# A change to a kernel

A Trainium2 kernel in raw Bass. Each change is traced through the code before it is run; then its result is given, and at the end why.

## The inputs

From the reference program:

~~~python
D_MODEL = 1024
BATCH = 1
SEQ = 1024
DEPTH = 2
DEC_BATCH = 8
DEC_SEQ = 4
PAST_LEN = 2048
PAGE_SIZE = 128
D_MIX = D_MODEL
D_A = D_MIX // 2
HEAD_A = 64
N_HEADS_A = D_A // HEAD_A
LORA_W = 64
LORA_A = 64
LORA_G = 128
D_A_PROJ = 3 * D_A + LORA_W + LORA_A + LORA_G
SPLITS_A = (D_A, 2 * D_A, 3 * D_A, 3 * D_A + LORA_W, 3 * D_A + LORA_W + LORA_A)
D_B = D_MIX - D_A
S5_GROUP = 16
N_GROUPS_B = D_B // S5_GROUP
S5_STATE = 64
D_IN_AB = D_A_PROJ + D_B
HEAD_C = 128
HALF_C = HEAD_C // 2
N_HEADS_C = D_MIX // HEAD_C
SCALE_C = HALF_C ** -0.5
Q_BLOCK = 128
D_FF = 4 * D_MODEL
RMS_EPS = 1e-6
GN_EPS = 64e-5
DECAY_SCALE = math.exp(-0.5)
LAMBDA_INIT = 0.8 - 0.6 * math.exp(-0.3 * 1)
NEG_INF = -1e30
F32 = jnp.float32
kernel_name = 'hybrid_rwkv7_s5_diffattn_decoder_step'
~~~

The reference program's inputs, by name, type and shape:

~~~text
x_prompt: float32 [1, 1024, 1024]
x_sample: float32 [8, 4, 1024]
state_shift: float32 [8, 1792]
state_wkv: float32 [8, 8, 64, 64]
state_ssm_re: float32 [8, 32, 64]
state_ssm_im: float32 [8, 32, 64]
cache_k: float32 [160, 128, 8, 128]
cache_v: float32 [160, 128, 8, 128]
page_table: int32 [8, 16]
c_prompt: float32 [1, 1024]
c_sample: float32 [8, 1024]
norm_mix: float32 [2, 1024]
norm_mlp: float32 [2, 1024]
norm_f: float32 [1024]
w_ada: float32 [2, 1024, 6144]
b_ada: float32 [2, 6144]
w_out: float32 [2, 1024, 1024]
w_up: float32 [2, 1024, 4096]
w_down: float32 [2, 4096, 1024]
w_in_ab: float32 [1024, 2304]
rwkv_mu: float32 [1792]
rwkv_w0: float32 [512]
rwkv_w_up: float32 [64, 512]
rwkv_a0: float32 [512]
rwkv_a_up: float32 [64, 512]
rwkv_g_up: float32 [128, 512]
rwkv_k_k: float32 [512]
rwkv_k_a: float32 [512]
rwkv_r_k: float32 [8, 64]
rwkv_lnx_w: float32 [512]
rwkv_lnx_b: float32 [512]
s5_lam_re: float32 [32, 64]
s5_lam_im: float32 [32, 64]
s5_log_dt: float32 [32]
s5_b_re: float32 [32, 64, 16]
s5_b_im: float32 [32, 64, 16]
s5_c_re: float32 [32, 16, 64]
s5_c_im: float32 [32, 16, 64]
s5_d: float32 [32, 16]
s5_w_glu: float32 [512, 512]
s5_b_glu: float32 [512]
diff_w_qkv: float32 [1024, 3072]
diff_lq1: float32 [64]
diff_lk1: float32 [64]
diff_lq2: float32 [64]
diff_lk2: float32 [64]
diff_subln: float32 [128]
~~~

## The kernel

This version passes the check below. Parts that the changes do not touch are left out, as marked.

~~~python
import math
from contextlib import ExitStack
import numpy as np
import concourse.bass as bass
from concourse import mybir
F32 = mybir.dt.float32
I32 = mybir.dt.int32
ALU = mybir.AluOpType
ACT = mybir.ActivationFunctionType
AX = mybir.AxisListType
P = 128
D = 1024
KT = D // P
TP, NB, TS = 1024, 8, 4
NS = NB * TS
T = TP + NS
CH = T // 3
CHUNKS = [(i * CH, (i + 1) * CH) for i in range(3)]
TILES = [(i * P, P) for i in range(TP // P)] + [(TP, NS)]
N_PAIR = 4
ZT = 14
C64 = 64
N_G, G_CH, S_ST = 32, 16, 64
L8 = 8
NC8 = TP // L8
H_C, PAGE, N_PAGES, N_POOL = 8, 128, 16, 160
EPS, GN_EPS = 1e-6, 64e-5
DECAY = math.exp(-0.5)
LAM0 = 0.8 - 0.6 * math.exp(-0.3)
NEG = -1e30
TWO_PI_HI = 6.28125
TWO_PI_LO = 2 * math.pi - TWO_PI_HI
ROUND = 1.5 * 2.0 ** 23
PI_IN = 3.1415925
VEC = {}
# ... lines 36 to 39 left out
N_VEC = sum(n for _, n in VEC.values())
SH_M, SC_M, G_M, SH_F, SC_F, G_F = range(0, 48, 8)
AT_ADA, AT_IN = 0, 48
AT_PAIRS = AT_IN + 1
AT_U = AT_PAIRS + 2 * N_PAIR
AT_GLU = AT_U + 2
AT_OUT = [AT_GLU + 1, None]
AT_MLP = [AT_OUT[0] + 4, None]
AT_QKV = AT_MLP[0] + 32
AT_OUT[1] = AT_QKV + 12
AT_MLP[1] = AT_OUT[1] + 4
N_ITEMS = AT_MLP[1] + 32
def weight_stream(w):
    def dense(src, k0, c0, n):
        return [[(src[k0:k0 + 1024, :], c0 + i * 256, 256)] for i in range(n)]
    def mlp(layer):
        return [x for q in range(4)
                for x in dense(w["w_up"][layer], 0, q * 1024, 4) + dense(w["w_down"][layer], q * 1024, 0, 4)]
# ... lines 58 to 64 left out
    items += dense(w["diff_w_qkv"], 0, 0, 12)
    items += dense(w["w_out"][1], 0, 0, 4) + mlp(1)
    assert len(items) == N_ITEMS
    return items
KIND = {step: kind for kind, steps in {
    "start": "step masks consts cond_sig silu vecs_turned cond_turned condT lam_dots lam_exps xin_turned xin_copied "
             "mod_copied mod_turned mod_biased zb_zero",
    "norm": "squares squares_used std h_ready",
    "tile": "set_done set_free relu x_mid x_part x_ready hidden mixed weights_used zb_ready zb_used",
    "mix_in": "lora_ready sg_ready lw_sig a_ready g_ready kk_sq rk_prod lx e_lx e_l e_nl kk_norm gn_std s0_turned s0_copied "
              "sfin_turned sout_ready gn_sq mix_ready",
    "chunk": "tm_turned tm_ready grams gram_masked d2 d2_copied d4 d4_copied d8 d8_copied f4p f_level level_p1 "
             "level_copied level_p2 akkv m_ready rhs_ready xy xy_copied zq zq_copied tt tt_ready rw_free o_sample "
# ... lines 78 to 88 left out
class Ledger:
    def __init__(self, nc, ctx, known):
        self.nc, self.ctx, self.known = nc, ctx, known
        self.sems, self.count, self.at = {}, {}, {}
    def sem(self, name):
        if name not in self.sems:
            self.sems[name] = self.ctx.enter_context(self.nc.semaphore(name))
        return self.sems[name]
    def sig(self, engine, *steps, by=1):
        name = f"{engine}_{KIND.get(steps[0][0], steps[0][0])}"
        self.count[name] = self.count.get(name, 0) + by
        for step in steps:
            self.at[step] = (name, self.count[name])
        return self.sem(name), by
    def when(self, *step):
        if self.known is None:
            return self.sem("first_build"), 1
        name, value = self.known[step]
        return self.sem(name), value
    def own(self, engine, step):
        name = f"{engine}_{KIND.get(step[0], step[0])}"
        return self.sem(name), self.count[name]
class Region:
    def __init__(self, buf, size):
        self.buf, self.size, self.at = buf, size, 0
    def take(self, *shape, parts=P):
        n = int(np.prod(shape))
        assert self.at + n <= self.size, (self.at, n, self.size)
        ap = self.buf[0:parts, self.at:self.at + n]
        self.at += n
        if len(shape) == 1:
            return ap
        names = " ".join(f"d{i}" for i in range(len(shape)))
        return ap.rearrange(f"p ({names}) -> p {names}", **{f"d{i}": s for i, s in enumerate(shape)})
def mid(ap, n):
    return ap.unsqueeze(1).to_broadcast([ap.shape[0], n, ap.shape[1]])
def rep(ap, n):
    return ap.unsqueeze(len(ap.shape)).to_broadcast(list(ap.shape) + [n])
def smp(ap):
    return ap[:, TP:T].rearrange("p (b q) -> p b q", q=TS)
# ... lines 129 to 132 left out
GROUPS = [(g, [(2 * g * P, P), (2 * g * P + P, P)], P) for g in range(4)] + [(4, [(TP, NS)], NS)]
class Memory:
    def __init__(self, nc, ctx):
        def sb(name, shape, dt=F32):
            return ctx.enter_context(nc.sbuf_tensor(name, shape, dt))
        def tiles(buf):
            return buf[:, 0:KT * T].rearrange("p (k t) -> p k t", t=T)
        self.xbuf, self.hbuf, self.mbuf = (sb(n, [P, KT * T]) for n in ("xbuf", "hbuf", "mbuf"))
        self.xT, self.hT, self.mT = tiles(self.xbuf), tiles(self.hbuf), tiles(self.mbuf)
        self.ring = sb("ring", [P, 4, 2048])
        WORK = 15900
# ... lines 144 to 149 left out
        self.modT = sb("modT", [P, 2, 48, 9])
        self.gain = sb("gain", [P, 2, 2, KT, 9])
        self.condT = sb("condT", [P, KT, 9])
# ... lines 153 to 156 left out
        self.banks = ctx.enter_context(nc.psum_tensor("banks", [P, 8, 512], F32))
        self.spill = nc.dram_tensor("x_spill", (P, KT * T), F32, kind="Internal").ap()
        h = self.hbuf
        self.vrows = h[:, 7100:7228]
        self.brows, self.crows, self.csig = h[0:96, 0:P], h[0:9, 1024:2048], h[0:9, 6000:7024]
        self.srows = h[0:8, 2048:2048 + ZT * P]
        self.lrows = h[0:1, 4096:4352]
        self.modrow = h[0:9, 4608:4864]
        self.sq = work[:, 0:2 * T].rearrange("p (i t) -> p i t", i=2)
        self.rstd = work[:, 2 * T:3 * T]
        r = Region(work, WORK)
        self.zb = r.take(1025 + 40)
        chunkwise = Region(work[:, 8:8 + 1024], 1024)
        self.XY, self.ZTt, self.QTt = chunkwise.take(2, 2, 2, C64), chunkwise.take(2, P), chunkwise.take(2, P)
# ... lines 171 to 212 left out
        self.CYr, self.q1, self.q2 = r.take(8, G_CH), r.take(8, G_CH), r.take(8, G_CH)
        self.ETx, self.Tm = r.take(8, P), r.take(8, P)
        self.Yq = self.ETx
        self.Yqs = r.take(4, P, parts=NB)
        r = Region(self.mbuf[:, 4 * T:8 * T], 4 * T)
        self.ETy, self.G1, self.G2, self.q3 = (r.take(8, P) for _ in range(4))
        self.qT, self.kT, self.oT = self.mT, self.xT, self.hT
        r = Region(work, WORK)
        self.V = r.take(9, D)
        self.Pp = r.take(2, 2, D)
        self.PTp = r.take(8, P)
        self.kout = self.Pp.rearrange("p a b d -> p (a b) d")
        self.st = r.take(2, 16)
        self.kTs = r.take(KT, NS)
        self.sq2 = self.Pp.rearrange("p a b d -> p (a b d)")[:, 0:T]
        self.r2 = self.Pp.rearrange("p a b d -> p (a b d)")[:, T:3 * T].rearrange("p (i t) -> p i t", i=2)
        self.qTs, self.nmask, self.csel = r.take(KT, NS), r.take(15, 4), r.take(NS)
        r = Region(self.xbuf, KT * T)
        self.KTp = r.take(2, KT, P)
        self.Ps = r.take(2048 + NS, parts=64)
        self.PTs = r.take(17, NS)
        self.Os = r.take(D, parts=NS)
# ... lines 235 to 241 left out
    def mask(self, i, n=P):
        return self.msk4[:, i, :] if n == NS else self.msk[:, i, :]
    def vec(self, name, i=0):
        r = VEC[name][0] + i
        return self.vecT[:, r:r + 1]
    def slot(self, n):
        return self.ring[:, n % 4, :]
    def wblock(self, n, width=256, at=0):
        return self.slot(n)[:, at:at + 8 * width].rearrange("p (k m) -> p k m", k=8)
    def page(self, n):
        return self.ring[:, (n % 8) // 2, (n % 2) * 1024:(n % 2) * 1024 + 1024]
def decoder_step(nc, a, o, known):
    with ExitStack() as ctx:
        led = Ledger(nc, ctx, known)
        m = Memory(nc, ctx)
        block = ctx.enter_context(nc.Block())
        sync_program(nc, block, led, m, a, o)
        gpsimd_program(nc, block, led, m, a, o)
        tensor_program(nc, block, led, m)
        vector_program(nc, block, led, m)
        scalar_program(nc, block, led, m)
        return led.at
def sync_program(nc, block, led, m, a, o):
    sig, when = led.sig, led.when
    @block.sync
    def _(sp):
        def load(dst, src, step):
            sp.dma_start(dst, src).then_inc(*sig("dma", step, by=16))
# ... lines 270 to 285 left out
        def weights(first, last):
            for n in range(first, last):
                if n >= 4:
                    sp.wait_ge(*when("weights_used", n - 4))
                if n == AT_OUT[1]:
                    sp.wait_ge(*when("pages_done"))
# ... lines 292 to 312 left out
        for b in range(NB):
            for kind, cache in enumerate(("cache_k", "cache_v")):
                for p in range(N_PAGES):
                    n = (b * 2 + kind) * N_PAGES + p
                    if n < 8:
                        sp.wait_ge(*when("weights_used", AT_OUT[1] - 4 + n // 2))
                    else:
                        sp.wait_ge(*when("page_used", n - 8))
# ... lines 321 to 327 left out
def gpsimd_program(nc, block, led, m, a, o):
    sig, when = led.sig, led.when
    @block.gpsimd
    def _(pool):
        def do(ins, *steps):
            steps = steps or (("step",),)
            ins.then_inc(*sig("pool", *steps))
            pool.wait_ge(*led.own("pool", steps[0]))
        def sel(ap, op, base, pattern, cm, fill=0.0):
            do(nc.gpsimd.affine_select(out=ap, in_=ap, compare_op=op, fill=fill, base=base,
                                       pattern=pattern, channel_multiplier=cm))
        def dma(dst, src, step):
            pool.dma_start(dst, src).then_inc(*sig("pooldma", step, by=16))
# ... lines 341 to 347 left out
        def block_diagonal(ap, n):
            blocks = ap.shape[1] // n
            v = ap.rearrange("p (b c) -> p b c", c=n)
            sel(v, ALU.is_ge, 0, [[-n, blocks], [0, n]], 1)
            sel(v, ALU.is_ge, n - 1, [[n, blocks], [0, n]], -1)
# ... lines 353 to 420 left out
            def rows(t):
                return t[0, t0:t0 + n].rearrange("t h d -> t (h d)")
            def srows(t):
                return t.rearrange("b q h d -> (b q) (h d)")
            pool.wait_ge(*when("v_rows", i))
            dma(rows(o["p_v"]) if i < 8 else srows(o["s_v"]), m.V[0:n, i, :], ("out",))
        for i, (t0, n) in enumerate(TILES):
            pool.wait_ge(*when("k_rows", i))
            dst = o["p_k"][0, t0:t0 + n].rearrange("t h d -> t (h d)") if i < 8 else \
                o["s_k"].rearrange("b q h d -> (b q) (h d)")
            pool.dma_start(dst, m.kout[0:n, i % 4, :]).then_inc(*sig(f"kout{i % 4}", ("k_out", i), by=16))
        for i, (t0, n) in enumerate(TILES):
            pool.wait_ge(*when("y_rows", i))
# ... lines 434 to 439 left out
        pool.wait_ge(*when("out"))
        pool.wait_ge(*when("s5_out"))
def tensor_program(nc, block, led, m):
    sig, when = led.sig, led.when
    banks = m.banks
    @block.tensor
    def _(pe):
        def mm(out, lhsT, rhs, start=True, stop=True):
            return nc.tensor.matmul(out, lhsT, rhs, start=start, stop=stop)
        def tr(out, in_):
            k = in_.shape[0]
            return nc.tensor.transpose(out, in_, m.ident[0:k, 0:k])
        n_tile = [0]
        def ptile(lhs, rhs, kts=KT, used=None):
            n = n_tile[0]
            n_tile[0] += 1
            if n >= 2:
                pe.wait_ge(*when("set_free", n - 2))
            for k in range(kts):
                for c, (t0, t1) in enumerate(CHUNKS):
                    last = mm(banks[:, 3 * (n % 2) + c, 0:CH], lhs(k), rhs(k)[:, t0:t1], k == 0, k == kts - 1)
            last.then_inc(*sig("pe", ("set_done", n), *([("weights_used", used)] if used is not None else [])))
        def dense_tiles(n0, items, src):
            for n in range(n0, n0 + items):
                pe.wait_ge(*when("weights_in", n))
                for half in range(2):
                    w = m.wblock(n)[:, :, half * P:half * P + P]
                    ptile(lambda k: w[:, k, :], lambda k: src[:, k, :], used=n if half else None)
# ... lines 468 to 478 left out
        for i, (t0, n) in enumerate(TILES):
            pe.wait_ge(*when("xin", i))
            for half in range(2):
# ... lines 482 to 486 left out
                last.then_inc(*sig("pe", ("xin_turned", i, half)))
        pe.wait_ge(*when("condT"))
        pe.wait_ge(*when("lam_exps"))
        mm(banks[:, 4, 0:2], m.mean1[0:1, :], m.lam[0:1, 2:4])
        for n in range(AT_ADA, AT_IN):
            pe.wait_ge(*when("weights_in", n))
            if n >= 2:
                pe.wait_ge(*when("mod_copied", n - 2))
            for k in range(KT):
                last = mm(banks[0:9, n % 2, 0:256], m.condT[:, k, :], m.wblock(n)[:, k, :], k == 0, k == KT - 1)
            last.then_inc(*sig("pe", ("weights_used", n)))
            pe.wait_ge(*when("mod_copied", n))
            if n >= 1:
                pe.wait_ge(*when("mod_biased", n - 1))
            for h in range(2):
                last = tr(banks[:, 3, h * 16:h * 16 + 9], m.modrow[:, h * P:h * P + P])
            last.then_inc(*sig("pe", ("mod_turned", n)))
        def norm_sums(tag):
            for k in range(KT):
                pe.wait_ge(*when("squares", tag, k))
                for c, (t0, t1) in enumerate(CHUNKS):
                    last = mm(banks[:, c, 0:CH], m.mean1[:, :], m.sq[:, k % 2, t0:t1], k == 0, k == KT - 1)
                last.then_inc(*sig("pe", ("squares_used", tag, k)))
        def free_banks():
            for n in (n_tile[0] - 2, n_tile[0] - 1):
                if n >= 0:
                    pe.wait_ge(*when("set_free", n))
# ... lines 514 to 556 left out
        for half in range(2):
            n = AT_U + half
            pe.wait_ge(*when("weights_in", n))
            for q in range(12):
# ... lines 561 to 567 left out
                for k in range(KT):
                    last = mm(out, m.hT[:, k, cols], m.wblock(n)[:, k, :], k == 0, k == KT - 1)
                last.then_inc(*sig("pe", ("u_done", i), *([("weights_used", n)] if q == 11 else [])))
        pe.wait_ge(*when("s5_in"))
        pe.wait_ge(*when("d_rows"))
# ... lines 573 to 589 left out
        for ft in range(4):
            w = m.slot(AT_GLU).rearrange("p (k c) -> p k c", k=4)
            ptile(lambda k: w[:, k, ft * P:ft * P + P], lambda k: m.yT[:, k, :], kts=4,
                  used=AT_GLU if ft == 3 else None)
        def out_and_mlp(layer):
            pe.wait_ge(*when("mixed", layer))
            dense_tiles(AT_OUT[layer], 4, m.mT if layer == 0 else m.oT)
            free_banks()
            norm_sums((layer, 1))
            pe.wait_ge(*when("h_ready", layer, 1))
            for q in range(4):
                dense_tiles(AT_MLP[layer] + 8 * q, 4, m.hT)
                pe.wait_ge(*when("hidden", layer, q))
                dense_tiles(AT_MLP[layer] + 8 * q + 4, 4, m.mT)
            free_banks()
# ... lines 605 to 608 left out
        for n in range(AT_QKV + 8, AT_QKV + 12):
            pe.wait_ge(*when("weights_in", n))
            for i, (t0, cnt) in enumerate(TILES):
# ... lines 612 to 614 left out
                for k in range(KT):
                    last = mm(banks[0:cnt, 6 + e % 2, 0:256], m.hT[:, k, t0:t0 + cnt], m.wblock(n)[:, k, :],
                              k == 0, k == KT - 1)
                last.then_inc(*sig("pe", ("v_done", e), *([("weights_used", n)] if i == 8 else [])))
        free_banks()
        for i, (t0, cnt) in enumerate(TILES):
# ... lines 621 to 625 left out
                last.then_inc(*sig("pe", ("k_turned", i, half)))
        for half in range(2):
            pe.wait_ge(*when("k_copied", 8, half))
        for e in (34, 35):
            pe.wait_ge(*when("v_copied", e))
        steps = [(h, i) for h in range(H_C) for i in range(8)]
        def scores(s):
            h, i = steps[s]
            if s:
                pe.wait_ge(*when("scores_free", s - 1))
            for c in range(2):
                cs = slice(64 * c, 64 * c + 64)
                for k0 in range(0, (i + 1) * P, 512):
                    k1 = min(k0 + 512, (i + 1) * P)
                    last = mm(banks[:, 2 * c + k0 // 512, 0:k1 - k0], m.qT[cs, h, i * P:i * P + P], m.kT[cs, h, k0:k1])
            last.then_inc(*sig("pe", ("scores", s)))
        def values(s):
            h, i = steps[s]
            pe.wait_ge(*when("probs", s))
            for b0 in range(0, i + 1, 4):
                bank = 4 + b0 // 4
                if s:
                    pe.wait_ge(*when("pt_copied", s - 1))
                for kb in range(b0, min(b0 + 4, i + 1)):
                    last = tr(banks[:, bank, (kb % 4) * P:(kb % 4) * P + P], m.Pp[:, s % 2, 0, kb * P:kb * P + P])
            last.then_inc(*sig("pe", ("pt_turned", s)))
            pe.wait_ge(*when("pt_copied", s))
            if s >= 2:
                pe.wait_ge(*when("o_copied", s - 2))
            for kb in range(i + 1):
                last = mm(banks[:, 6 + s % 2, 0:P], m.V[:, kb, h * P:h * P + P], m.PTp[:, kb, :], kb == 0, kb == i)
            last.then_inc(*sig("pe", ("o_done", s)))
        scores(0)
        for s in range(len(steps)):
            if s + 1 < len(steps):
                scores(s + 1)
            values(s)
        tensor_sample_attention(pe, led, m, mm, tr)
        pe.wait_ge(*when("oT_done"))
        for h in range(H_C):
            pe.wait_ge(*when("o_sq", h))
            ptile(lambda k: m.mean1[:, :], lambda k: m.sq2, kts=1)
        out_and_mlp(1)
# ... lines 669 to 677 left out
def tensor_rwkv_group(pe, led, m, mm, tr, j, g, tl, n):
    sig, when = led.sig, led.when
    banks = m.banks
    nt, sample = len(tl), n == NS
    units = [(t, h) for t in range(nt) for h in range(2)]
    Dd, Dt, FF, FT, PW, TM, XY, KR = m.Dd, m.Dt, m.FF, m.FT, m.PW, m.TM, m.XY, m.KR
    def cell(bank, i, rows=n, cols=n):
        return banks[0:rows, bank, i * P:i * P + cols]
    if g:
# ... lines 687 to 691 left out
    for h in range(2):
        hs = slice(64 * h, 64 * h + 64)
        for t, (t0, _) in enumerate(tl):
            both = KR[hs, :, t0:t0 + n]
            def two(bank):
                return banks[0:n, bank, t * 256:t * 256 + 256].rearrange("p (i t) -> p i t", i=2)[:, :, 0:n]
            mm(two(2 + h), m.Kf[hs, t0:t0 + n], both)
# ... lines 699 to 705 left out
        last = mm(cell(1, i), Dd[0:n, i, 0:n], Dt[0:n, i, 0:n])
# ... lines 707 to 709 left out
        last = mm(cell(7, i), PW[0:n, 0, i, 0:n], FF[0:n, i, 0:n])
# ... lines 711 to 736 left out
        last = mm(banks[0:n, 4, u * C64:u * C64 + C64], m.AKK[0:n, u, 0:n], TM[0:n, t, 2, h * C64:h * C64 + C64])
# ... lines 738 to 741 left out
        last = mm(cell(5, 2 * t + h, n, P), FF[0:n, 2 * t + h, 0:n], m.RHS[0:n, t, h, :, :])
    last.then_inc(*sig("pe", ("xy", j, g)))
    pe.wait_ge(*when("xy_copied", j, g))
    for t in range(nt):
        def both_heads(bank):
            return banks[:, bank, 0:256].rearrange("p (h t) -> p h t", h=2)[:, :, 0:n]
        us = slice(2 * t, 2 * t + 2)
        mm(both_heads(t), XY[0:n, t, 0, :, :], m.ARB[0:n, us, 0:n])
        mm(both_heads(2 + t), TM[0:n, t, 2, :], m.ARK[0:n, us, 0:n], True, False)
        last = mm(both_heads(2 + t), XY[0:n, t, 1, :, :], m.ARB[0:n, us, 0:n], False, True)
# ... lines 752 to 776 left out
        for half in range(2):
# ... lines 778 to 789 left out
    sig, when = led.sig, led.when
    banks = m.banks
# ... lines 792 to 799 left out
        last = tr(banks[:, gg // 2, c0 + 136:c0 + 144], m.UsA[:, g, 0:8, :].rearrange("p j n -> p (j n)"))
# ... lines 801 to 808 left out
        last = tr(banks[:, 6 + gg // 4, (gg % 4) * P:(gg % 4) * P + P], m.ABx[:, gg, :, :].rearrange("p j n -> p (j n)"))
# ... lines 810 to 812 left out
        last = tr(banks[:, 6 + gg // 4, (gg % 4) * P:(gg % 4) * P + P], m.ABy[:, gg, :, :].rearrange("p j n -> p (j n)"))
# ... lines 814 to 819 left out
        last = mm(banks[:, 4 + gg // 2, c0:c0 + 144], m.ETy[:, gg, :], m.UT[:, gg, :])
# ... lines 821 to 830 left out
        last = mm(outs, m.h0[:, 0, :, g], carry, False, True)
# ... lines 832 to 842 left out
    sig, when = led.sig, led.when
    banks = m.banks
    pe.wait_ge(*when("o_copied", 63))
    pe.wait_ge(*when("o_copied", 62))
    def turn_page(b, p):
        n = b * 2 * N_PAGES + p
        e = b * N_PAGES + p
        pe.wait_ge(*when("page_in", n))
        for half in range(2):
            if e:
                pe.wait_ge(*when("page_copied", e - 1, half))
            for q in range(4):
                h = half * 4 + q
                last = tr(banks[:, 4 + half, q * P:q * P + P], m.page(n)[:, h * P:h * P + P])
            last.then_inc(*sig("pe", ("page_turned", e, half), *([("page_used", n)] if half else [])))
# ... lines 858 to 863 left out
        def qh(h):
            return m.qpad[:, b % 2, h * 64:h * 64 + 64]
# ... lines 866 to 905 left out
def vector_program(nc, block, led, m):
    sig, when = led.sig, led.when
    banks, v = m.banks, nc.vector
    vec, mask = m.vec, m.mask
    @block.vector
    def _(ve):
        def do(ins, *steps):
            steps = steps or (("step",),)
            ins.then_inc(*sig("vector", *steps))
            ve.wait_ge(*led.own("vector", steps[0]))
        def tt(out, x, y, op, *steps):
            do(v.tensor_tensor(out, x, y, op), *steps)
        def ts(out, x, s1, o1, s2=None, o2=None, steps=()):
            do(v.tensor_scalar(out, x, s1, None, o1) if o2 is None else v.tensor_scalar(out, x, s1, s2, o1, o2), *steps)
        def stt(out, x, s, y, o1, o2, *steps):
            do(v.scalar_tensor_tensor(out=out, in0=x, scalar=s, in1=y, op0=o1, op1=o2), *steps)
        def cp(out, x, *steps):
            do(v.tensor_copy(out, x), *steps)
        def red(out, x, op, *steps):
            do(v.tensor_reduce(out, x, AX.X, op), *steps)
        n_tile = [0]
        def next_set():
            n = n_tile[0]
            n_tile[0] += 1
            return n, 3 * (n % 2)
        V_ = dict(ve=ve, do=do, tt=tt, ts=ts, stt=stt, cp=cp, red=red)
# ... lines 932 to 946 left out
        for i in range(2):
            q, k = m.lrows[:, 128 * i:128 * i + 64], m.lrows[:, 128 * i + 64:128 * i + 128]
            tt(q, q, k, ALU.mult)
            red(m.lam[0:1, i:i + 1], q, ALU.add, *([("lam_dots",)] if i else []))
        for n in range(48):
            layer, s = n // 24, (n % 24) * 2
            ve.wait_ge(*when("mod_turned", n))
            tt(m.modT[:, layer, s:s + 2, :], banks[:, 3, 0:32].rearrange("p (m b) -> p m b", b=16)[:, :, 0:9],
               rep(m.bT[:, layer * 48 + s:layer * 48 + s + 2], 9), ALU.add, ("mod_biased", n))
        cp(m.lam[:, 4:6], banks[:, 4, 0:2])
        tt(m.lam[:, 6:7], m.lam[:, 4:5], m.lam[:, 5:6], ALU.subtract)
        ts(m.lam[:, 6:7], m.lam[:, 6:7], -float(D), ALU.mult, -LAM0, ALU.add)
        for layer in range(2):
            for w, (sc, nm) in enumerate(((SC_M, "norm_mix"), (SC_F, "norm_mlp"))):
# ... lines 961 to 964 left out
        def norm(layer, w):
            ve.wait_ge(*when("std", (layer, w)))
            do(v.reciprocal(m.rstd, m.rstd))
            for k in range(KT):
                h, x = m.hT[:, k, :], m.xT[:, k, :]
                last = [("h_ready", layer, w)] if k == KT - 1 else []
                if layer == 2:
                    stt(h, x, vec("norm_f", k), m.rstd, ALU.mult, ALU.mult, *last)
                    continue
                G, sh = m.gain[:, layer, w, k, :], m.modT[:, layer, (SH_M, SH_F)[w] + k, :]
                stt(h[:, 0:TP], x[:, 0:TP], G[:, 0:1], m.rstd[:, 0:TP], ALU.mult, ALU.mult)
                ts(h[:, 0:TP], h[:, 0:TP], sh[:, 0:1], ALU.add)
                tt(smp(h), smp(x), smp(m.rstd), ALU.mult)
                tt(smp(h), smp(h), rep(G[:, 1:9], TS), ALU.mult)
                tt(smp(h), smp(h), rep(sh[:, 1:9], TS), ALU.add, *last)
# ... lines 980 to 985 left out
        def shifted(dst, zi, n):
            mu = vec("rwkv_mu", zi)
            z, zp = m.zb[:, 1:1 + TP], m.zb[:, 0:TP]
            s = m.zb[:, 1025:1065].rearrange("p (b q) -> p b q", q=5)
            ve.wait_ge(*when("zb_ready", n))
            tt(dst[:, 0:TP], zp, z, ALU.subtract)
            stt(dst[:, 0:TP], dst[:, 0:TP], mu, z, ALU.mult, ALU.add)
            tt(smp(dst), s[:, :, 0:4], s[:, :, 1:5], ALU.subtract)
            stt(smp(dst), smp(dst), mu, s[:, :, 1:5], ALU.mult, ALU.add, ("zb_used", n))
        shifted(m.lora, 12, next_set()[0])
        shifted(m.sgd, 13, next_set()[0])
        for j in range(N_PAIR):
# ... lines 998 to 1005 left out
            KK = KR[:, 0, :]
# ... lines 1007 to 1033 left out
            def ch(ap):
                return ap[:, 0:TP].rearrange("p (c t) -> p c t", t=C64)
# ... lines 1036 to 1089 left out
        def out_and_mlp(layer):
            ve.wait_ge(*when("x_back", layer))
            residual(layer, G_M, 8, ("x_mid", layer))
            norm(layer, 1)
            for q in range(4):
                for k in range(8):
                    n, s = next_set()
                    ve.wait_ge(*when("relu", n))
                    tt(m.mT[:, k, :], m.mT[:, k, :], m.mT[:, k, :], ALU.mult, *([("hidden", layer, q)] if k == 7 else []))
                residual(layer, G_F, 8, ("x_ready", layer + 1) if q == 3 else ("x_part", layer, q))
        out_and_mlp(0)
        norm(1, 0)
        for _ in range(16):
            next_set()
        for h in range(H_C):
            for i in range(8):
                s = h * 8 + i
                nk = (i + 1) * P
                P0, P1, st = m.Pp[:, s % 2, 0, 0:nk], m.Pp[:, s % 2, 1, 0:nk], m.st[:, s % 2, :]
                ve.wait_ge(*when("scores", s))
                for c in range(2):
                    diag = banks[:, 2 * c + i // 4, (i % 4) * P:(i % 4) * P + P]
                    tt(diag, diag, mask(CAUSAL), ALU.add)
                    row = banks[:, 2 * c:2 * c + 2, :].rearrange("p b k -> p (b k)")[:, 0:nk]
                    red(st[:, c:c + 1], row, ALU.max)
                ts(st[:, 2:4], st[:, 0:2], -1.0, ALU.mult, steps=[("row_max", s)])
                ve.wait_ge(*when("scores_free", s))
                do(v.reciprocal(st[:, 6:8], st[:, 4:6]))
                tt(st[:, 8:9], st[:, 7:8], m.lam[:, 6:7], ALU.mult)
                ts(P0, P0, st[:, 6:7], ALU.mult)
                stt(P0, P1, st[:, 8:9], P0, ALU.mult, ALU.add, ("probs", s))
        vector_sample_attention(nc, led, m, V_)
        ts(m.ss[:, 0:1], vec("diff_subln"), 1.0 - LAM0, ALU.mult)
        for h in range(H_C):
            next_set()
            ve.wait_ge(*when("o_std", h))
            do(v.reciprocal(m.r2[:, h % 2, :], m.r2[:, h % 2, :]))
# ... lines 1127 to 1130 left out
def vector_rwkv_group(nc, led, m, V_, j, g, tl, n):
    when = led.when
    ve, do, tt, ts, stt, cp = (V_[x] for x in ("ve", "do", "tt", "ts", "stt", "cp"))
    banks, mask, ident = m.banks, m.mask, m.ident
# ... lines 1135 to 1139 left out
    for h in range(2):
        def gram(bank, i):
            return banks[0:n, bank, 0:nt * 256].rearrange("p (t i c) -> p t i c", i=2, c=P)[:, :, i, 0:n]
        us = slice(h, k, 2)
# ... lines 1144 to 1151 left out
    F = FF[0:n, 0:k, 0:n]
    ts(F, Dt[0:n, 0:k, 0:n], -1.0, ALU.mult)
    tt(F, F, mid(ident[0:n, 0:n], k), ALU.add, ("gram_masked", j, g))
    def cells(bank):
        return banks[0:n, bank, 0:k * P].rearrange("p (u t) -> p u t", t=P)[:, :, 0:n]
    ve.wait_ge(*when("d2", j, g))
# ... lines 1158 to 1192 left out
    TT, SBD, QO, WC = m.TT, m.SBD, m.QO, m.WC
# ... lines 1194 to 1211 left out
    for half in range(2):
# ... lines 1213 to 1225 left out
def vector_s5(nc, led, m, V_):
    when = led.when
    ve, do, tt, ts, stt, cp = (V_[x] for x in ("ve", "do", "tt", "ts", "stt", "cp"))
    banks, v = m.banks, nc.vector
    A, S, M = ALU.add, ALU.subtract, ALU.mult
# ... lines 1231 to 1256 left out
    def cmul(xr, xi, yr, yi, outr, outi, t1, t2):
        tt(t1, xr, yr, M)
        tt(t2, xi, yi, M)
        tt(t1, t1, t2, S)
        tt(t2, xr, yi, M)
        tt(outi, xi, yr, M)
        tt(outi, outi, t2, A)
        cp(outr, t1)
# ... lines 1265 to 1324 left out
        def power(xo, yo, xi, yi):
            tt(xo, xi, ar, M)
            tt(m.q1, yi, ai, M)
            tt(m.q2, xi, ai, M)
            tt(xo, xo, m.q1, S)
            tt(yo, yi, ar, M)
            tt(yo, yo, m.q2, A)
# ... lines 1332 to 1365 left out
        for half in range(2):
# ... lines 1367 to 1369 left out
        for half in range(2):
# ... lines 1371 to 1373 left out
        for half in range(4):
# ... lines 1375 to 1401 left out
    when = led.when
    ve, do, tt, ts, stt, cp, red = (V_[x] for x in ("ve", "do", "tt", "ts", "stt", "cp", "red"))
    banks, v, ident = m.banks, nc.vector, m.ident
# ... lines 1405 to 1423 left out
    def qpad(b):
        if b >= 2:
            ve.wait_ge(*when("page_scored", (b - 2) * N_PAGES + 15))
        pad = m.qpad[:, b % 2, :].rearrange("p (h s) -> p h s", s=72)
        for c in range(2):
            cs = slice(64 * c, 64 * c + 64)
            cp(pad[cs, :, 4 * c:4 * c + 4], m.qTs[cs, :, b * 4:b * 4 + 4], *([("qpad", b)] if c else []))
# ... lines 1431 to 1467 left out
def scalar_program(nc, block, led, m):
    sig, when = led.sig, led.when
    banks, vec = m.banks, m.vec
    @block.scalar
    def _(ac):
        def do(ins, *steps):
            steps = steps or (("step",),)
            ins.then_inc(*sig("scalar", *steps))
            ac.wait_ge(*led.own("scalar", steps[0]))
        def act(out, x, f, *steps, bias=0.0, scale=1.0, accum=None):
            kw = {"accum_out": accum} if accum is not None else {}
            do(nc.scalar.activation(out, x, f, bias=bias, scale=scale, **kw), *steps)
        def cp(out, x, *steps):
            do(nc.scalar.copy(out, x), *steps)
        n_tile = [0]
        def next_set():
            n = n_tile[0]
            n_tile[0] += 1
            return n, 3 * (n % 2)
# ... lines 1487 to 1490 left out
                ac.wait_ge(*when("xin_turned", i, half))
                cp(m.xT[:, 4 * half:4 * half + 4, t0:t0 + n],
                   banks[:, 6 + half, :].rearrange("p (q t) -> p q t", q=4)[:, :, 0:n], ("xin_copied", i, half),
                   *([("xin_used", i)] + ([("x_ready", 0)] if i == 8 else []) if half else []))
        ac.wait_ge(*when("lam_dots"))
        act(m.lam[0:1, 2:4], m.lam[0:1, 0:2], ACT.Exp, ("lam_exps",))
        for n in range(48):
            ac.wait_ge(*when("weights_used", n))
            if n:
                ac.wait_ge(*when("mod_turned", n - 1))
            cp(m.modrow, banks[0:9, n % 2, 0:256], ("mod_copied", n))
        def squares(layer, w):
            for k in range(KT):
                if k >= 2:
                    ac.wait_ge(*when("squares_used", (layer, w), k - 2))
                act(m.sq[:, k % 2, :], m.xT[:, k, :], ACT.Square, ("squares", (layer, w), k))
            ac.wait_ge(*when("squares_used", (layer, w), KT - 1))
            for c, (t0, t1) in enumerate(CHUNKS):
                act(m.rstd[:, t0:t1], banks[:, c, 0:CH], ACT.Sqrt, *([("std", (layer, w))] if c == 2 else []),
                    bias=m.eps[:, 0:1])
        squares(0, 0)
        def roots(dst, step, **kw):
            n, s = next_set()
            ac.wait_ge(*when("set_done", n))
            for c, (t0, t1) in enumerate(CHUNKS):
                act(dst[:, t0:t1], banks[:, s + c, 0:CH], ACT.Sqrt, *([step, ("set_free", n)] if c == 2 else []), **kw)
        last_z = [None]
        def z_rows(zi):
            n, s = next_set()
            ac.wait_ge(*when("set_done", n))
            if last_z[0] is None:
                ac.wait_ge(*when("zb_zero"))
            else:
                ac.wait_ge(*when("zb_used", last_z[0]))
# ... lines 1525 to 1570 left out
        for i, (bank, cnt) in enumerate(((0, 512), (1, 512), (2, 512), (3, 256))):
# ... lines 1572 to 1627 left out
        def out_and_mlp(layer):
            for _ in range(8):
                next_set()
            ac.wait_ge(*when("x_mid", layer))
            squares(layer, 1)
            for q in range(4):
                for k in range(8):
                    n, s = next_set()
                    ac.wait_ge(*when("set_done", n))
                    for c, (t0, t1) in enumerate(CHUNKS):
                        act(m.mT[:, k, t0:t1], banks[:, s + c, 0:CH], ACT.Relu,
                            *([("relu", n), ("set_free", n)] if c == 2 else []))
                for _ in range(8):
                    next_set()
            ac.wait_ge(*when("x_ready", layer + 1))
# ... lines 1643 to 1649 left out
            for c, (t0, t1) in enumerate(CHUNKS):
                steps = [("set_free", n)] + ([("qk_ready",)] if i == 15 else []) if c == 2 else []
                if i < 8:
                    act(m.qT[:, i, t0:t1], banks[:, s + c, 0:CH], ACT.Copy, *steps, scale=0.125)
                else:
                    cp(m.kT[:, i - 8, t0:t1], banks[:, s + c, 0:CH], *steps)
        cp(m.kTs, m.kT[:, :, TP:T])
        cp(m.qTs, m.qT[:, :, TP:T], ("qs_saved",))
        ac.wait_ge(*when("s5_out"))
        for e in range(36):
            i, t0, cnt = e % 9, *TILES[e % 9]
            c0 = (e // 9) * 256
            ac.wait_ge(*when("v_done", e))
            cp(m.V[0:cnt, i, c0:c0 + 256], banks[0:cnt, 6 + e % 2, 0:256], ("v_copied", e),
               *([("v_rows", i)] if e >= 27 else []))
# ... lines 1665 to 1667 left out
                if i >= 4 and half == 0:
                    ac.wait_ge(*when("k_out", i - 4))
                cp(m.kout[0:cnt, i % 4, half * 512:half * 512 + 512], banks[0:cnt, half, :], ("k_copied", i, half),
                   *([("k_rows", i)] if half else []))
        for i in range(5, 9):
            ac.wait_ge(*when("k_out", i))
        for s in range(64):
            h, i = s // 8, s % 8
            nk = (i + 1) * P
            st = m.st[:, s % 2, :]
            def finish(s):
                h, i = s // 8, s % 8
                ac.wait_ge(*when("pt_turned", s))
                for b0 in range(0, i + 1, 4):
                    b1 = min(b0 + 4, i + 1)
                    cp(m.PTp[:, b0:b1, :], banks[:, 4 + b0 // 4, 0:(b1 - b0) * P].rearrange("p (b q) -> p b q", q=P),
                       *([("pt_copied", s)] if b1 == i + 1 else []))
                ac.wait_ge(*when("o_done", s))
                cp(m.oT[:, h, i * P:i * P + P], banks[:, 6 + s % 2, 0:P], ("o_copied", s))
            ac.wait_ge(*when("row_max", s))
            if s >= 2:
                ac.wait_ge(*when("pt_turned", s - 2))
            for c in range(2):
                row = banks[:, 2 * c:2 * c + 2, :].rearrange("p b k -> p (b k)")[:, 0:nk]
                act(m.Pp[:, s % 2, c, 0:nk], row, ACT.Exp, *([("scores_free", s)] if c else []),
                    bias=st[:, 2 + c:3 + c], accum=st[:, 4 + c:5 + c])
            if s:
                finish(s - 1)
        finish(63)
        scalar_sample_attention(nc, ac, led, m, act, cp)
        ac.wait_ge(*when("oT_done"))
        for h in range(H_C):
            act(m.sq2, m.oT[:, h, :], ACT.Square, ("o_sq", h))
            if h >= 2:
                ac.wait_ge(*when("o_normed", h - 2))
# ... lines 1703 to 1705 left out
        for i, (t0, cnt) in enumerate(TILES):
            for half in range(2):
# ... lines 1708 to 1710 left out
                cp(m.yrow[0:cnt, i % 2, half * 512:half * 512 + 512], banks[0:cnt, 6 + half, :],
                   ("y_row_copied", i, half), *([("y_rows", i)] if half else []))
def scalar_sample_attention(nc, ac, led, m, act, cp):
    when = led.when
    banks = m.banks
    for b in range(NB):
        for p in range(N_PAGES):
            e = b * N_PAGES + p
            ac.wait_ge(*when("page_turned", e, 0))
            if e >= 2:
                ac.wait_ge(*when("page_scored", e - 2))
            cp(m.KTp[:, p % 2, 0:4, :], banks[:, 4, :].rearrange("p (h k) -> p h k", h=4), ("page_copied", e, 0))
        ac.wait_ge(*when("s_max", b))
        ss = m.ss[0:64, :]
        if b:
            ac.wait_ge(*when("pts_done", b - 1))
        act(m.Ps[:, 0:2048], banks[0:64, 0:4, :].rearrange("p b k -> p (b k)"), ACT.Exp, bias=ss[:, 3:4],
            accum=ss[:, 4:5])
        act(m.Ps[:, 2048:2048 + NS], m.Sn, ACT.Exp, ("s_exp", b), bias=ss[:, 3:4], accum=ss[:, 5:6])
_OUTS = [("y_prompt", (1, 1024, 1024)), ("y_sample", (8, 4, 1024)), ("p_shift", (1, 1792)), ("p_wkv", (1, 8, 64, 64)),
# ... lines 1731 to 1733 left out
def kernel(**inputs):
# ... lines 1735 to 1737 left out
    def build(known):
        nc = bacc.Bacc("TRN2", target_bir_lowering=False, num_devices=1)
        a = {k[3:]: nc.dram_tensor(k, v.shape, mybir.dt.from_np(v.dtype), kind="ExternalInput").ap()
             for k, v in arrays.items()}
        o = {n: nc.dram_tensor(f"out_{n}", s, F32, kind="ExternalOutput").ap() for n, s in _OUTS}
        return nc, decoder_step(nc, a, o, known)
# ... lines 1744 to 1748 left out
~~~

## The check

Each version is built for the chip and then run in the instruction-level simulator with its race detector on. The run must end, and the outputs must be finite and agree with the reference within bounds. A version can fail by a data race, a semaphore race, a deadlock, NaN or inf, wrong values, a read of memory that it has not written, or a refusal by the build. The simulator fills memory that was never written with NaN and refuses most reads of bytes that still belong to an earlier tile.

## Change 1, to the kernel above

~~~diff
--- before.py
+++ after.py
@@ -68,7 +68,7 @@
     return items
 KIND = {step: kind for kind, steps in {
     "start": "step masks consts cond_sig silu vecs_turned cond_turned condT lam_dots lam_exps xin_turned xin_copied "
-             "mod_copied mod_turned mod_biased zb_zero",
+             "mod_sums mod_biased zb_zero",
     "norm": "squares squares_used std h_ready",
     "tile": "set_done set_free relu x_mid x_part x_ready hidden mixed weights_used zb_ready zb_used",
     "mix_in": "lora_ready sg_ready lw_sig a_ready g_ready kk_sq rk_prod lx e_lx e_l e_nl kk_norm gn_std s0_turned s0_copied "
@@ -161,7 +161,6 @@
         self.brows, self.crows, self.csig = h[0:96, 0:P], h[0:9, 1024:2048], h[0:9, 6000:7024]
         self.srows = h[0:8, 2048:2048 + ZT * P]
         self.lrows = h[0:1, 4096:4352]
-        self.modrow = h[0:9, 4608:4864]
         self.sq = work[:, 0:2 * T].rearrange("p (i t) -> p i t", i=2)
         self.rstd = work[:, 2 * T:3 * T]
         r = Region(work, WORK)
@@ -216,16 +215,17 @@
         self.Yqs = r.take(4, P, parts=NB)
         r = Region(self.mbuf[:, 4 * T:8 * T], 4 * T)
         self.ETy, self.G1, self.G2, self.q3 = (r.take(8, P) for _ in range(4))
-        self.qT, self.kT, self.oT = self.mT, self.xT, self.hT
+        self.qT, self.kT = self.mT, self.xT
+        self.oT = self.qT
         r = Region(work, WORK)
         self.V = r.take(9, D)
-        self.Pp = r.take(2, 2, D)
         self.PTp = r.take(8, P)
-        self.kout = self.Pp.rearrange("p a b d -> p (a b) d")
-        self.st = r.take(2, 16)
+        self.Pp = self.hbuf[:, 0:6 * D].rearrange("p (a b d) -> p a b d", a=3, b=2)
+        self.kout = self.hbuf[:, 0:4 * D].rearrange("p (a d) -> p a d", a=4)
+        self.st = r.take(3, 16)
         self.kTs = r.take(KT, NS)
-        self.sq2 = self.Pp.rearrange("p a b d -> p (a b d)")[:, 0:T]
-        self.r2 = self.Pp.rearrange("p a b d -> p (a b d)")[:, T:3 * T].rearrange("p (i t) -> p i t", i=2)
+        self.sq2 = self.hbuf[:, 0:T]
+        self.r2 = self.hbuf[:, T:3 * T].rearrange("p (i t) -> p i t", i=2)
         self.qTs, self.nmask, self.csel = r.take(KT, NS), r.take(15, 4), r.take(NS)
         r = Region(self.xbuf, KT * T)
         self.KTp = r.take(2, KT, P)
@@ -491,16 +491,12 @@
         for n in range(AT_ADA, AT_IN):
             pe.wait_ge(*when("weights_in", n))
             if n >= 2:
-                pe.wait_ge(*when("mod_copied", n - 2))
-            for k in range(KT):
-                last = mm(banks[0:9, n % 2, 0:256], m.condT[:, k, :], m.wblock(n)[:, k, :], k == 0, k == KT - 1)
-            last.then_inc(*sig("pe", ("weights_used", n)))
-            pe.wait_ge(*when("mod_copied", n))
-            if n >= 1:
-                pe.wait_ge(*when("mod_biased", n - 1))
-            for h in range(2):
-                last = tr(banks[:, 3, h * 16:h * 16 + 9], m.modrow[:, h * P:h * P + P])
-            last.then_inc(*sig("pe", ("mod_turned", n)))
+                pe.wait_ge(*when("mod_biased", n - 2))
+            for half in range(2):
+                for k in range(KT):
+                    last = mm(banks[:, n % 2, half * 16:half * 16 + 9], m.wblock(n)[:, k, half * P:half * P + P],
+                              m.condT[:, k, :], k == 0, k == KT - 1)
+            last.then_inc(*sig("pe", ("mod_sums", n), ("weights_used", n)))
         def norm_sums(tag):
             for k in range(KT):
                 pe.wait_ge(*when("squares", tag, k))
@@ -593,7 +589,7 @@
                   used=AT_GLU if ft == 3 else None)
         def out_and_mlp(layer):
             pe.wait_ge(*when("mixed", layer))
-            dense_tiles(AT_OUT[layer], 4, m.mT if layer == 0 else m.oT)
+            dense_tiles(AT_OUT[layer], 4, m.mT)
             free_banks()
             norm_sums((layer, 1))
             pe.wait_ge(*when("h_ready", layer, 1))
@@ -629,37 +625,35 @@
         for e in (34, 35):
             pe.wait_ge(*when("v_copied", e))
         steps = [(h, i) for h in range(H_C) for i in range(8)]
-        def scores(s):
-            h, i = steps[s]
-            if s:
-                pe.wait_ge(*when("scores_free", s - 1))
+        for s in range(len(steps) + 2):
             for c in range(2):
-                cs = slice(64 * c, 64 * c + 64)
-                for k0 in range(0, (i + 1) * P, 512):
-                    k1 = min(k0 + 512, (i + 1) * P)
-                    last = mm(banks[:, 2 * c + k0 // 512, 0:k1 - k0], m.qT[cs, h, i * P:i * P + P], m.kT[cs, h, k0:k1])
-            last.then_inc(*sig("pe", ("scores", s)))
-        def values(s):
-            h, i = steps[s]
-            pe.wait_ge(*when("probs", s))
-            for b0 in range(0, i + 1, 4):
-                bank = 4 + b0 // 4
-                if s:
-                    pe.wait_ge(*when("pt_copied", s - 1))
-                for kb in range(b0, min(b0 + 4, i + 1)):
-                    last = tr(banks[:, bank, (kb % 4) * P:(kb % 4) * P + P], m.Pp[:, s % 2, 0, kb * P:kb * P + P])
-            last.then_inc(*sig("pe", ("pt_turned", s)))
-            pe.wait_ge(*when("pt_copied", s))
-            if s >= 2:
-                pe.wait_ge(*when("o_copied", s - 2))
-            for kb in range(i + 1):
-                last = mm(banks[:, 6 + s % 2, 0:P], m.V[:, kb, h * P:h * P + P], m.PTp[:, kb, :], kb == 0, kb == i)
-            last.then_inc(*sig("pe", ("o_done", s)))
-        scores(0)
-        for s in range(len(steps)):
-            if s + 1 < len(steps):
-                scores(s + 1)
-            values(s)
+                if s < len(steps):
+                    h, i = steps[s]
+                    cs = slice(64 * c, 64 * c + 64)
+                    if s:
+                        pe.wait_ge(*when("scores_free", s - 1, c))
+                    for k0 in range(0, (i + 1) * P, 512):
+                        k1 = min(k0 + 512, (i + 1) * P)
+                        last = mm(banks[:, 2 * c + k0 // 512, 0:k1 - k0], m.qT[cs, h, i * P:i * P + P], m.kT[cs, h, k0:k1])
+                    last.then_inc(*sig("pe", ("scores", s, c)))
+                if s < 2:
+                    continue
+                h, i = steps[s - 2]
+                if c == 0:
+                    pe.wait_ge(*when("probs", s - 2))
+                    if s >= 3:
+                        pe.wait_ge(*when("pt_copied", s - 3))
+                    for kb in range(i + 1):
+                        last = tr(banks[:, 4 + kb // 4, (kb % 4) * P:(kb % 4) * P + P],
+                                  m.Pp[:, (s - 2) % 3, 0, kb * P:kb * P + P])
+                    last.then_inc(*sig("pe", ("pt_turned", s - 2)))
+                else:
+                    pe.wait_ge(*when("pt_copied", s - 2))
+                    if s >= 4:
+                        pe.wait_ge(*when("o_copied", s - 4))
+                    for kb in range(i + 1):
+                        last = mm(banks[:, 6 + s % 2, 0:P], m.V[:, kb, h * P:h * P + P], m.PTp[:, kb, :], kb == 0, kb == i)
+                    last.then_inc(*sig("pe", ("o_done", s - 2)))
         tensor_sample_attention(pe, led, m, mm, tr)
         pe.wait_ge(*when("oT_done"))
         for h in range(H_C):
@@ -950,8 +944,8 @@
             red(m.lam[0:1, i:i + 1], q, ALU.add, *([("lam_dots",)] if i else []))
         for n in range(48):
             layer, s = n // 24, (n % 24) * 2
-            ve.wait_ge(*when("mod_turned", n))
-            tt(m.modT[:, layer, s:s + 2, :], banks[:, 3, 0:32].rearrange("p (m b) -> p m b", b=16)[:, :, 0:9],
+            ve.wait_ge(*when("mod_sums", n))
+            tt(m.modT[:, layer, s:s + 2, :], banks[:, n % 2, 0:32].rearrange("p (m b) -> p m b", b=16)[:, :, 0:9],
                rep(m.bT[:, layer * 48 + s:layer * 48 + s + 2], 9), ALU.add, ("mod_biased", n))
         cp(m.lam[:, 4:6], banks[:, 4, 0:2])
         tt(m.lam[:, 6:7], m.lam[:, 4:5], m.lam[:, 5:6], ALU.subtract)
@@ -1101,23 +1095,25 @@
         norm(1, 0)
         for _ in range(16):
             next_set()
-        for h in range(H_C):
-            for i in range(8):
-                s = h * 8 + i
+        for s in range(65):
+            if s < 64:
+                i = s % 8
                 nk = (i + 1) * P
-                P0, P1, st = m.Pp[:, s % 2, 0, 0:nk], m.Pp[:, s % 2, 1, 0:nk], m.st[:, s % 2, :]
-                ve.wait_ge(*when("scores", s))
+                st = m.st[:, s % 3, :]
                 for c in range(2):
+                    ve.wait_ge(*when("scores", s, c))
                     diag = banks[:, 2 * c + i // 4, (i % 4) * P:(i % 4) * P + P]
                     tt(diag, diag, mask(CAUSAL), ALU.add)
                     row = banks[:, 2 * c:2 * c + 2, :].rearrange("p b k -> p (b k)")[:, 0:nk]
-                    red(st[:, c:c + 1], row, ALU.max)
-                ts(st[:, 2:4], st[:, 0:2], -1.0, ALU.mult, steps=[("row_max", s)])
-                ve.wait_ge(*when("scores_free", s))
+                    do(v.tensor_reduce(st[:, 2 + c:3 + c], row, AX.X, ALU.max, negate=True), ("row_max", s, c))
+            if s >= 1:
+                nk = ((s - 1) % 8 + 1) * P
+                P0, P1, st = m.Pp[:, (s - 1) % 3, 0, 0:nk], m.Pp[:, (s - 1) % 3, 1, 0:nk], m.st[:, (s - 1) % 3, :]
+                ve.wait_ge(*when("scores_free", s - 1, 1))
                 do(v.reciprocal(st[:, 6:8], st[:, 4:6]))
                 tt(st[:, 8:9], st[:, 7:8], m.lam[:, 6:7], ALU.mult)
                 ts(P0, P0, st[:, 6:7], ALU.mult)
-                stt(P0, P1, st[:, 8:9], P0, ALU.mult, ALU.add, ("probs", s))
+                stt(P0, P1, st[:, 8:9], P0, ALU.mult, ALU.add, ("probs", s - 1))
         vector_sample_attention(nc, led, m, V_)
         ts(m.ss[:, 0:1], vec("diff_subln"), 1.0 - LAM0, ALU.mult)
         for h in range(H_C):
@@ -1494,11 +1490,6 @@
                    *([("xin_used", i)] + ([("x_ready", 0)] if i == 8 else []) if half else []))
         ac.wait_ge(*when("lam_dots"))
         act(m.lam[0:1, 2:4], m.lam[0:1, 0:2], ACT.Exp, ("lam_exps",))
-        for n in range(48):
-            ac.wait_ge(*when("weights_used", n))
-            if n:
-                ac.wait_ge(*when("mod_turned", n - 1))
-            cp(m.modrow, banks[0:9, n % 2, 0:256], ("mod_copied", n))
         def squares(layer, w):
             for k in range(KT):
                 if k >= 2:
@@ -1671,29 +1662,29 @@
                    *([("k_rows", i)] if half else []))
         for i in range(5, 9):
             ac.wait_ge(*when("k_out", i))
-        for s in range(64):
-            h, i = s // 8, s % 8
-            nk = (i + 1) * P
-            st = m.st[:, s % 2, :]
-            def finish(s):
-                h, i = s // 8, s % 8
-                ac.wait_ge(*when("pt_turned", s))
-                for b0 in range(0, i + 1, 4):
-                    b1 = min(b0 + 4, i + 1)
-                    cp(m.PTp[:, b0:b1, :], banks[:, 4 + b0 // 4, 0:(b1 - b0) * P].rearrange("p (b q) -> p b q", q=P),
-                       *([("pt_copied", s)] if b1 == i + 1 else []))
-                ac.wait_ge(*when("o_done", s))
-                cp(m.oT[:, h, i * P:i * P + P], banks[:, 6 + s % 2, 0:P], ("o_copied", s))
-            ac.wait_ge(*when("row_max", s))
-            if s >= 2:
-                ac.wait_ge(*when("pt_turned", s - 2))
+        for s in range(66):
             for c in range(2):
-                row = banks[:, 2 * c:2 * c + 2, :].rearrange("p b k -> p (b k)")[:, 0:nk]
-                act(m.Pp[:, s % 2, c, 0:nk], row, ACT.Exp, *([("scores_free", s)] if c else []),
-                    bias=st[:, 2 + c:3 + c], accum=st[:, 4 + c:5 + c])
-            if s:
-                finish(s - 1)
-        finish(63)
+                if s < 64:
+                    nk = (s % 8 + 1) * P
+                    st = m.st[:, s % 3, :]
+                    ac.wait_ge(*when("row_max", s, c))
+                    if s >= 3 and c == 0:
+                        ac.wait_ge(*when("pt_turned", s - 3))
+                    row = banks[:, 2 * c:2 * c + 2, :].rearrange("p b k -> p (b k)")[:, 0:nk]
+                    act(m.Pp[:, s % 3, c, 0:nk], row, ACT.Exp, ("scores_free", s, c),
+                        bias=st[:, 2 + c:3 + c], accum=st[:, 4 + c:5 + c])
+                if s < 2:
+                    continue
+                h, i = (s - 2) // 8, (s - 2) % 8
+                if c == 0:
+                    ac.wait_ge(*when("pt_turned", s - 2))
+                    if s >= 3:
+                        ac.wait_ge(*when("o_done", s - 3))
+                    cp(m.PTp[:, 0:i + 1, :], banks[:, 4:6, :].rearrange("p b (c q) -> p (b c) q", q=P)[:, 0:i + 1, :],
+                       ("pt_copied", s - 2))
+                else:
+                    ac.wait_ge(*when("o_done", s - 2))
+                    cp(m.oT[:, h, i * P:i * P + P], banks[:, 6 + s % 2, 0:P], ("o_copied", s - 2))
         scalar_sample_attention(nc, ac, led, m, act, cp)
         ac.wait_ge(*when("oT_done"))
         for h in range(H_C):
~~~

### Trace

1. The diff in order.
 - KIND "start": `mod_copied mod_turned` become `mod_sums`.
 - Memory: `modrow` removed; `oT` moves from `hT` to `qT` (mbuf); `Pp` (now 3 slots), `kout`, `sq2` and `r2` move from work to hbuf; `st` has 3 rows.
 - PE ADA loop: weights are stationary and condT moving, with results in banks `n % 2`, columns 0:9 and 16:25. It waits `mod_biased n-2`.
 - PE `out_and_mlp`: source is always `mT`.
 - PE attention: scores and scores_free are per c; transposes and values run two steps behind.
 - Vector ADA: reads bank `n % 2` instead of 3.
 - Vector attention: `tensor_reduce(..., negate=True)` into st[2+c]; probs is one step behind.
 - Scalar: the mod copy loop is removed; attention is pipelined over 66 trips.

2. ADA arithmetic. lhsT is `m.wblock(n)[:, k, half*P:...]`, [128,128]; rhs is `condT[:, k, :]`, [128,9]; the output is 128 partitions by 9 columns. The old path made [9,256] and transposed each half into columns h*16. The layout in `modT[:, layer, s:s+2, :]` is the same. Half 1 starts in the bank after half 0 has finished all 8 k, so clearing has_written bits leaves half 0's data intact (the Trainium skill, PSUM page: only bits are cleared). The values are right.

3. ADA semaphores. `sig("pe", ("mod_sums", n), ("weights_used", n))` takes its name from the first step, pe_start, and one increment on the last matmul records both. Sync's `when("weights_used", n-4)` looks up pe_start with the matching count. PE alone raises it. Matmuls complete in program order, so no foreign increment can satisfy the wait.

4. ADA bank reuse inside the loop. n=0 and n=1 have no wait here. Before them PE waits `lam_exps`, which scalar raises after all its xin copies and after vector's `lam_dots`. n=2 rewrites bank 0 after mod_biased 0; n=24 rewrites bank 0 after 22; n=47 rewrites bank 1 after 45. At the end of the loop PE has waited for mod_biased only up to 45. Vector's reads of bank 0 for n=46 and bank 1 for n=47 are still open.

5. Who writes banks 0 and 1 next? `norm_sums` writes `banks[:, c, 0:CH]`, c = 0..2, 352 columns, so columns 0:32 of banks 0 and 1 are covered. Its printed wait is `when("squares", tag, k)` only. In scalar, squares for tag (0,0) comes from `squares(0, 0)`, now directly after the `lam_exps` activation: k=0 and k=1 need no further wait. Formerly the scalar loop waited for `weights_used` 47 and ran the copy before squares, and PE waited `mod_copied` n itself, so banks 0 and 1 had been read by then; vector read bank 3 instead. That protection went with the removed loop.

6. Can another printed line order vector's mod_biased 46/47 before that PE write? `free_banks` waits set_free only and with n_tile 0 waits for nothing. Scalar never waits mod_biased. Squares read xT and write work, no dependency on modT. `h_ready` depends on vector's norm, but that comes after `std`, which itself needs norm_sums. The PE lines 514 to 556 containing the first call are left out; the diff does not alter them, and the old code's banks 0 to 2 gave no need for a vector wait there.

7. Timing at n=47. PE issues 16 small matmuls, raises mod_sums 47, and its squares are long ready. It writes bank 0 and then bank 1, k=0. Vector wakes on mod_sums 47 and reads bank 1 (possibly still on bank 0 for 46). Nothing orders the two; PE write and vector read meet in one bank on the same partitions. This is an unordered access to the same bytes, and the first start=True write would overwrite the sums.

8. Attention scores. PE trip s, c writes banks 2c, 2c+1 after scores_free(s-1,c), raised by the exp that reads them; vector's masking and max precede via row_max(s-1,c). c=0 and c=1 use disjoint banks. No conflict here.

9. Three-slot buffers. Exp s=3 rewrites Pp slot 0 after pt_turned(0), which follows probs(0), thus after vector's reads of P0, P1 and st slot 0. Vector at s=3 rewrites st[2:4] of slot 0 after waiting scores_free(0,1) in trip 1. Both reuses are ordered.

10. Deadlock check. PE trip s needs probs(s-2) from vector trip s-1, which needs scores(s-1,1) from PE trip s-1 and scores_free(s-2,1) from scalar trip s-2. PE c=1 needs pt_copied(s-2), from scalar trip s, needing row_max(s,0), pt_turned(s-2) and o_done(s-3), all issued earlier. First trips 0, 1 skip the tail; trips 64 and 65 drain steps 62 and 63. Vector trip 64 raises probs 63. The waits form no cycle.

11. PT and O banks. Transposes into 4, 5 wait pt_copied(s-3); the PTp copy waits o_done(s-3); values into bank 6+s%2 wait o_copied(s-4), and scalar reads the same parity. The merged `(b c)` view reads i+1 blocks, all written.

12. Does `oT = qT` destroy live queries? Block (h,i) of qT is read only by scores of that step, and the copy waits o_done of the same step, later on PE. Sample queries were saved in qTs. Layer 1's dense source mT is the same buffer.

13. hbuf use. kout is written after scalar has waited v_done 35, the last printed hT read. Exps wait k_out 4 to 8. Pp takes 6144 of 8448 elements; r2 ends at 3168. Final norm rewrites hT later. The sample-attention placement lines are partly left out. The Trainium skill does not say whether `negate=True` is accepted; the reduce sends -max to a bias, the right sign.

14. Weighing. Attention's riskiest access, the PTp overwrite, is ordered by o_done(s-3). The early fault is norm_sums over banks 0 and 1 with mod_biased 46 and 47 unawaited; only a hidden wait in the omitted PE lines could save it. The forecast is a data race in the start phase, before any value is compared.

Verdict before the run: it fails with a data race (chance of passing: 17 in 100).

### Result

The version failed with a data race.

~~~text
PsumBankConflict: PSUM bank conflict (core 0): PE WRITE(banks) and the earlier DVE READ(banks) both use PSUM bank 0, partitions 0-31, and nothing orders them: the earlier instruction is DVE instruction #60 and engine PE is only synchronized with DVE instructions through #59.
Prior Instruction I-18967 : DVE TensorTensor wait:S[pe_start]>=67 out=[dt.float32@modT_set+828:[[864, 128], [1, 18]]] in=[dt.float32@banks_set:[[4096, 128], [16, 2], [1, 9]], dt.float32@bT_set+92:[[96, 128], [1, 2], [0, 9]]] op=AluOpType.add  update:S[vector_start]++1
Current Instruction I-5462 :  PE Matmult wait:S[scalar_norm]>=1 out=[dt.float32@banks_set:[[4096, 128], [1, 352]]] in=[dt.float32@work_set:[[15900, 128], [1, 352]], dt.float32@mean1_set:[[128, 128], [1, 128]]] start_tensor_calc=True stop_tensor_calc=False tile_size=(128, 128) tile_position=(0, 0) 
~~~

## Trying a fix

Steps 4 to 7 found this fault. DVE #60, waiting `pe_start` 67, is the add for n=46: offset 828 is 432 + 44*9. It reads bank 0, which the PE matmul, gated only by `scalar_norm` 1, overwrites. PE needs `mod_biased` 47, covering bank 1 too.

~~~diff
--- before.py
+++ after.py
@@ -498,4 +498,5 @@
                               m.condT[:, k, :], k == 0, k == KT - 1)
             last.then_inc(*sig("pe", ("mod_sums", n), ("weights_used", n)))
+        pe.wait_ge(*when("mod_biased", AT_IN - 1))
         def norm_sums(tag):
             for k in range(KT):
~~~

One wait after the loop puts both last bias reads before any write of `norm_sums`, since vector raises 46 and 47 in order on one semaphore. Vector needs only `mod_sums` 47, already issued, so no cycle forms. The remaining risk is a fault that the early stop hid: `kTs` and `qTs` now lie lower in work and are written before scalar waits `s5_out`, and the omitted lines may place sample buffers in mbuf, where `oT` now lives. Chance of passing: 77 in 100.

The patched version failed with a data race.

~~~text
RaceCondition: Single-core race (core 0)
WRITE(work) without proper synchronization with prior op READ(work) that updates pooldma_s5_out to 16, but this WRITE only waited on pooldma_s5_out >= 0. The prior op is SDMA packets on SWDGE queue 0 (qPoolDynamic) engines 0,1,2,3,4,5,6,7,8,9,10,11,12,13,14,15 (#52 on engine 0).
Prior Instruction I-4400 :  PL DMACopy wait:S[scalar_s5]>=48 out=[dt.float32@out_s_ssm_re_set:[[64, 128], [1, 64]]] in=[dt.float32@work_set+10720:[[15900, 128], [1, 64]]] queue=qPoolDynamic mode=Copy oob_is_err=True cce_op=AluOpType.bypass single_packet=False ant_dge_precooked=False  update:S[pooldma_s5_out]+=16
Current Instruction I-29337 : ACT TensorCopy wait:S[scalar_start]>=349 out=[dt.float32@work_set+10544:[[15900, 128], [1, 256]]] in=[dt.float32@mbuf_set+1024:[[8448, 128], [1056, 8], [1, 32]]]  update:S[scalar_attend]++1
~~~

### A second try, on top of the first

The first fault is gone: the run passes the first `norm_sums`, and a fault it hid now shows. The pool DMA into `out_s_ssm_re` reads work 10720:10784. The ACT copy is `cp(m.qTs, ...)`, writing 10544:10800; it precedes `ac.wait_ge(*when("s5_out"))`, hence the 0. The change set this off by taking `Pp` out of the work Region: `V` 9216, `PTp` 1024, `st` 48 and `kTs` 256 put `qTs` at 10544, formerly 14624. `kTs`, `nmask` and `csel` fell by 4080 too. A repair must order these writes or restore disjoint places. An earlier scalar wait would order scalar's two copies; the writers of `nmask` and `csel` are left out. A gap of 4*D - 16 returns all four to their old offsets.

~~~diff
--- before.py
+++ after.py
@@ -224,4 +224,5 @@
         self.kout = self.hbuf[:, 0:4 * D].rearrange("p (a d) -> p a d", a=4)
         self.st = r.take(3, 16)
+        r.take(4 * D - 16)
         self.kTs = r.take(KT, NS)
         self.sq2 = self.hbuf[:, 0:T]
~~~

`kTs` returns to 14368 and `qTs` to 14624, clear of the source at 10720; the Region ends at 14972, below 15900. `PTp` and `st` keep their new low places, but their first writes follow `v_copied` 35, which scalar raises after `s5_out`. The remaining risk is in the sample phase: left-out lines may place buffers in mbuf over `oT`, or in hbuf over `Pp`. That weighs less than the exact return of the passing offsets. Chance of passing: 80 in 100.

The patched version passed the check.

The pass confirms both edits together; the patched version was not run on a chip. They cure the two faults: the wait orders bank reuse, and `r.take(4 * D - 16)` makes the places disjoint again. The gap was not run alone. It gives up the 4080 elements per partition that the change had freed in work. Moving scalar's `s5_out` wait ahead of the `kTs` copy would order both copies after the S5 output DMAs instead.

## Why change 1 failed

The rule is in the message and on the Trainium skill's PSUM page: a PE write and a vector read in one bank and quadrant must be ordered. The page says a collision raises an error and gives wrong reads, and a late vector read would also find overwritten sums, so the results on a chip can be wrong when the two meet (not run). In the passing kernel vector read bank 3, which `norm_sums` does not touch, and PE waited `mod_copied` n for scalar's reads of banks 0 and 1.

The second rule is for DMA sources: a compute engine may overwrite bytes that a DMA reads only when it is ordered after the DMA has finished reading them, for instance by the full count of that DMA's completion semaphore, through its own wait or through an engine that has waited. The second message shows this rule broken. Before the change the two saved copies needed no such wait against that read, because `Pp` stood in front of them in work and kept them off its bytes.

The trace in hindsight. The forecast was right. Steps 4 and 5 decided it: PE has waited "only up to 45", and `norm_sums` takes banks 0 and 1 on `squares` alone.

Step 6 rested on left-out PE lines. The result settles that doubt, since PE was synchronized only through #59. The first run stopped there, so it did not test steps 8 to 13 on attention. The patched version passed with those lines as the change wrote them: the build accepts `negate=True`, and the values agree with the reference.

One place was never traced: with `Pp` gone from work, `kTs` and `qTs` move down by 4080 elements, and no step asked what held those bytes before. The second run answered for `qTs`: an S5 output DMA could still be reading there. No run shown isolates `kTs`, `nmask` or `csel`.

To carry over. When a change moves an engine's reads into PSUM banks that a later phase overwrites, follow the producer's last trips past the loop: a wait on n - 2 leaves the final two reads open unless the next writer is ordered after them. When it takes a buffer out of a packed region, recount the offset of each buffer behind it and ask which DMA or engine may still be using those bytes.
